# A change to a kernel

A Trainium2 kernel in Tile. Each change is traced through the code before it is run; then its result is given, and at the end why.

## The inputs

From the reference program:

~~~python
D_MODEL = 1024
BATCH = 1
SEQ = 512
DEPTH = 1
GRID_W = 64
CTX_LEN = 256
N_MIX_GROUPS = 4
D_GROUP = D_MODEL // N_MIX_GROUPS
D_MIX = N_MIX_GROUPS * D_GROUP
A_HEADS = 4
A_QK = 32
A_V = D_GROUP // A_HEADS
Q_BLOCK = 128
ROPE_BASE = 10000.0
B_HEADS = 4
B_DIM = D_GROUP // B_HEADS
WIN_R = 8
WIN_C = 16
POOL_SIZES = (2, 4, 8, 16)
POOL_CH = D_GROUP // len(POOL_SIZES)
HY_CH = D_GROUP
HY_ORDER = 2
HY_SHORT = 3
HY_BANDS = 16
HY_EMB = 1 + 2 * HY_BANDS
HY_HIDDEN = 64
HY_SIN_FREQ = 1.0
HY_MIN_DECAY = math.log(1e-2) / 1.5
HY_MAX_DECAY = math.log(1e-2) / 0.3
D_IN = 2 * A_HEADS * 2 * A_QK + A_HEADS * A_V + 3 * B_HEADS * B_DIM + D_GROUP + (HY_ORDER + 1) * HY_CH
N_EXPERTS = 16
N_EXPERT_GROUPS = 4
TOPK_GROUPS = 1
TOP_K = 2
D_EXPERT = 512
EPS = 1e-6
F32 = jnp.float32
DEPTH_2 = 2
N_META = 16
BLOCK = 128
META_PAD = BLOCK - N_META
RMS_EPS = 1e-6
NEG_INF = -1e30
LRU_WIDTH = D_MODEL // 2
LRU_HEADS = 8
LRU_BLOCK_W = LRU_WIDTH // LRU_HEADS
CONV_W = 4
LRU_C = 8.0
def setup_inputs(seed=0):
    out = dict(first_inputs(seed))
    for name, value in second_inputs(seed + 1).items():
        if name != "x":
            out[name + "_2"] = value
    return out
def setup_inputs(seed=0):
    import zlib
    import numpy as np
    out = dict(_drawn_inputs(seed))
    spreads = {}
    factors = {'a_lambda': 8.0,
     'b_rpb': 8.0,
     'mix_norm_ab_2': 3.708,
     'lru_b_a_2': 44.077,
     'lru_b_i_2': 32.54,
     'q_norm_2': 8.0,
     'k_norm_2': 8.0,
     'attn_sinks_2': 200.0,
     'mix_norm_ret_2': 75.863,
     'lru_conv_b_2': 4.927,
     'ffn_norm_2': 8.0}
    for name, (base, spread) in spreads.items():
        noise = np.random.default_rng([zlib.crc32(name.encode()), seed]).standard_normal(out[name].shape)
        drawn = base * np.exp(spread * noise) if base else spread * noise
        out[name] = jnp.asarray(drawn.astype(out[name].dtype))
    for name, factor in factors.items():
        out[name] = (out[name] * factor).astype(out[name].dtype)
    return out
~~~

## The kernel

This version passes the check below. Parts that the changes do not touch are left out, as marked.

~~~python
import itertools
import math
from contextlib import ExitStack
import numpy as np
import concourse.bass as bass
import concourse.tile as tile
from concourse import mybir
P = 128
def f32(a):
    return np.ascontiguousarray(a, dtype=np.float32)
SMALLS = [("ada_b", 48), ("n1g", 8), ("n2g", 8), ("fing", 8), ("pscale", 2), ("hsw", 18), ("hsb", 6),
          ("hskip", 4), ("subln", 1), ("fb1", 1), ("fb2", 1), ("rb", 16), ("alam", 128), ("mnab", 8),
# ... lines 13 to 95 left out
    wo = I["ab_w_out_2"][0]
# ... lines 97 to 242 left out
I32 = mybir.dt.int32
# ... lines 244 to 251 left out
class Bld:
# ... lines 253 to 258 left out
    def t(self, pool, shape, dt=F32, tag=None, bufs=None):
        kw = {}
        if bufs is not None:
            kw["bufs"] = bufs
        return pool.tile(shape, dt, name=self.nm(tag or "t"), tag=tag, **kw)
    def split(self, hi, lo, src, lo_eng=None, hi_eng=None):
# ... lines 265 to 269 left out
        self.last = i, (lo_eng or nc.vector).tensor_tensor(lo, src, hi.bitcast(F32), op=ALU.subtract)
    def new_raw(self, ring):
        tag, bufs = next(self.raws)
        return self.t(ring, [P, self.ringw], tag=tag, bufs=bufs)
    def new_hl(self, ring):
        i, bufs = next(self.hls)
        return [self.t(ring, [P, self.ringw], F32R, tag=t + i, bufs=bufs) for t in ("whi", "wlo")]
    def ring_of(self, ring, hl):
        self.ring, self.ringw = ring, 1024
        self.raws, self.hls = itertools.repeat(("raw", None)), itertools.repeat(("", hl))
# ... lines 280 to 293 left out
def load_split(b, ring, src, width=1024, lo_eng=None, raw=None):
    nc = b.nc
    if raw is None:
        raw = b.new_raw(ring)
    hi, lo = b.new_hl(ring)
    b.load = nc.sync.dma_start(raw[:, :width], src).ins
    b.split(hi[:, :width], lo[:, :width], raw[:, :width], lo_eng=lo_eng)
    return hi, lo
def block1_start(b, pool, ps):
    nc, tc, A = b.nc, b.tc, b.A
    sm, ident = b.smv, b.ident
    V, S_, G, T_ = nc.vector, nc.scalar, nc.gpsimd, nc.tensor
    ring = b.ring
# ... lines 307 to 313 left out
    for n, g in enumerate((0, 2, 1, 3)):
        pa = b.t(ps, [P, 512], tag="ada", bufs=2)
        for c in range(4):
            w = b.t(ring, [P, 1024], tag="raw")
# ... lines 318 to 342 left out
        V.tensor_scalar(xn[i], xn[i], r, None, op0=ALU.mult)
# ... lines 344 to 359 left out
    V, S_, G, T_ = nc.vector, nc.scalar, nc.gpsimd, nc.tensor
# ... lines 361 to 374 left out
    for w, src, dst, bias in ((w1, zT, h1, "fb1"), (w2, h1, h2[0:64], "fb2")):
# ... lines 376 to 412 left out
def hyena_spectra(b, pool, ps, sF, dF, sqa):
    nc, A = b.nc, b.A
    V, S_, T_ = nc.vector, nc.scalar, nc.tensor
# ... lines 416 to 430 left out
    for m, (src, dst) in enumerate(((sF, (0, 2)), (dF, (1,)))):
        w = []
        for kk in range(2):
            raw = b.t(b.ring, [P, 1024], tag="raw")
            nc.sync.dma_start(raw, A["dft"][2 * m + kk])
            tags = [["h3", "fsq", "fsa", "dec"][2 * kk + i] if m == 0 else "xin" for i in range(2)]
            hl = [b.t(pool, [P, 1024], F32R, tag=t_, bufs=6 if m else 1) for t_ in tags]
            b.split(hl[0], hl[1], raw)
# ... lines 439 to 444 left out
        if m == 0:
            raw = b.t(b.ring, [P, 1024], tag="raw")
            nc.sync.dma_start(raw[:, :512], A["dft"][5][:, :512])
            fx = b.t(pool, [P, 2, 512], F32R, tag="hw3")
            hi, lo = fx[:, 0], fx[:, 1]
            b.split(hi, lo, raw[:, :512])
# ... lines 451 to 455 left out
    V, S_, sm = b.nc.vector, b.nc.scalar, b.smv
# ... lines 457 to 461 left out
    V.tensor_scalar(s, e, 2.0, None, op0=ALU.add)
    V.reciprocal(s, s)
    V.tensor_tensor(s, s, e, op=ALU.mult)
    V.tensor_tensor(s2, s, s, op=ALU.mult)
    V.memset(acc, 1.0 / 19)
    for k in range(8, -1, -1):
        V.tensor_tensor(acc, acc, s2, op=ALU.mult)
        V.tensor_scalar(acc, acc, 1.0 / (2 * k + 1), None, op0=ALU.add)
    V.tensor_tensor(acc, acc, s, op=ALU.mult)
    V.tensor_scalar(y, y, 0.0, None, op0=ALU.max)
    V.scalar_tensor_tensor(sp8, acc, 2.0, y, op0=ALU.mult, op1=ALU.add)
    V.tensor_scalar(sp8, sp8, 8.0, None, op0=ALU.mult)
# ... lines 474 to 479 left out
def ada_rest(b):
# ... lines 481 to 485 left out
    raw = b.t(b.mixp, [P, 2, 1024], tag="mixAB")
    for k in range(32):
        w = raw[:, k % 2]
# ... lines 489 to 502 left out
def tm(b, vh, vl):
# ... lines 504 to 507 left out
    for c in range(2):
        hi, lo = load_split(b, b.ring, b.A["w_tm"][c])
# ... lines 510 to 555 left out
def block1_mix(b, dbg):
    nc, tc, A = b.nc, b.tc, b.A
    c0, sm, ident, pp = b.c0, b.smv, b.ident, b.pers1
    V, S_, G, T_ = nc.vector, nc.scalar, nc.gpsimd, nc.tensor
    ring = b.ring
# ... lines 561 to 566 left out
    with tc.tile_pool(name="start", bufs=1, reuse_waits="tile") as pool, \
            tc.tile_pool(name="psS", bufs=1, space=PSUM, reuse_waits="tile") as ps:
# ... lines 569 to 586 left out
        G.tensor_tensor(a, a, s, op=ALU.add)
        return a
    def q_A(g):
        qr = rope_q(fm(b, load_split(b, ring, A["w_fm"][g], lo_eng=G), hl, 512), 32.0 ** -0.5)
# ... lines 591 to 600 left out
    for g in range(2):
        w = load_split(b, ring, A["w_fm"][2 + g], lo_eng=G)
# ... lines 603 to 607 left out
    for g in range(2):
        w = load_split(b, ring, A["w_fm"][6 + g], lo_eng=G)
# ... lines 610 to 617 left out
    for g in range(2):
        w = load_split(b, ring, A["w_fm"][16 + g], lo_eng=G)
# ... lines 620 to 643 left out
    rawsel = b.t(ring, [P, 1024], tag="raw")
# ... lines 645 to 664 left out
        V.tensor_tensor(o_, o_, R, op=ALU.mult)
# ... lines 666 to 706 left out
    for j in (4, 5, 0, 1, 2, 3):
        ps = fm(b, load_split(b, ring, A["w_fm"][10 + j], lo_eng=G), hl, 512)
# ... lines 709 to 714 left out
    for g in range(2):
        ps = fm(b, load_split(b, ring, A["w_fm"][4 + g], lo_eng=G), hl, 512)
        q_ = [q[:, g].rearrange("p (c r) -> p c r", r=8) for q in qB]
        S_.activation(q_[0], by_column(ps), AF.Copy, scale=0.125)
        V.scalar_tensor_tensor(q_[1], by_column(ps), 0.125, q_[0].bitcast(F32), op0=ALU.mult, op1=ALU.subtract)
# ... lines 720 to 724 left out
def near(b, resB, xs, qB, kB, vB, mixAB, out_norm):
    nc, tc, A = b.nc, b.tc, b.A
    V, S_, G, T_ = nc.vector, nc.scalar, nc.gpsimd, nc.tensor
    with ExitStack() as es:
# ... lines 729 to 737 left out
        def table(h):
            bias = b.t(b.ring, [P, 1024], tag="raw")
# ... lines 740 to 743 left out
            for t in range(0, 4, 4 if h else 1):
                ts_ = slice(t, t + 4) if h else slice(t, t + 1)
                b.split(*[x[:, ts_] for x in bt], b3[:, ts_], lo_eng=G if h else None)
# ... lines 747 to 795 left out
        next(conv)
        due = 0
        def fill(t):
            nonlocal due
            due += t
            while due > 0:
                due -= next(conv, due)
# ... lines 803 to 816 left out
def pool_mix(b, pool, mixP):
    nc, A = b.nc, b.A
    S_, G = nc.scalar, nc.gpsimd
    ic = b.t(b.ring, [P, 1024], tag="raw")
    nc.sync.dma_start(ic, A["invcnt"])
    ic = ic.rearrange("p (a n) -> p a n", a=2)
    for i in range(2):
        ps = fm(b, load_split(b, b.ring, A["w_fm"][8 + i]), b.hl, 512)
# ... lines 825 to 839 left out
        for (o, src, w) in ((0, s1, sl), (64, s2, sh_)):
# ... lines 841 to 847 left out
def dft_split(b, pool):
    CS = []
    for m in range(2):
        d = b.t(pool, [P, 2, 4, 512], F32R, tag=f"CS{m}")
        for kk in range(2):
            raw = b.t(b.ring, [P, 1024], tag="raw")
            b.nc.sync.dma_start(raw, b.A["dft"][2 * m + kk])
            r2 = raw.rearrange("p (a n) -> p a n", a=2)
# ... lines 856 to 858 left out
def hyena_conv(b, pool, xs, CS):
    nc, tc, A = b.nc, b.tc, b.A
    sm, ident = b.smv, b.ident
    V, S_, G, T_ = nc.vector, nc.scalar, nc.gpsimd, nc.tensor
# ... lines 863 to 865 left out
    raw = b.t(b.ring, [P, 1024], tag="raw")
    nc.sync.dma_start(raw, A["dft"][4])
    FM = b.t(pool, [P, 2, 1024], F32R, tag="FM")
    b.split(FM[:, 0], FM[:, 1], raw)
    yield
    def longconv(src, order):
        vt = [b.t(pool, [P, 4, 256], F32R, tag=f"vt{i}") for i in range(2)]
        for t_ in range(4):
            ps = b.mm()
            for i in range(2):
                T_.transpose(ps[:, 128 * i:128 * i + 128], src[i][:, 128 * t_:128 * t_ + 128], ident)
            b.split(vt[0][:, t_], vt[1][:, t_], ps[:, :256])
            yield 0.3
        Y = [b.t(pool, [P, 4, 512], F32R, tag=f"Y{i}") for i in range(2)]
        for f in range(4):
            Kt = b.t(pool, [P, 768], tag="Kt", bufs=2)
            nc.sync.dma_start(Kt, b.Kd[order, f])
            ps = b.mm()
            for m in range(2):
                def lh(i, k):
                    if m == 1 and f == 0:
                        return FM[:, i, 128 * k:128 * k + 128]
                    return CS[m][:, i, k, 128 * f:128 * f + 128]
                b.mm3(ps[:, 256 * m:256 * m + 256], [(lh(0, k), lh(1, k), vt[0][:, k], vt[1][:, k]) for k in range(4)])
                yield 1.3
            t1, t2 = b.t(pool, [P, 512], tag="ct1", bufs=2), b.t(pool, [P, 512], tag="ct2")
            V.tensor_tensor(t1, ps, Kt[:, 0:512], op=ALU.mult)
            V.tensor_tensor(t2, ps, Kt[:, 256:768], op=ALU.mult)
            G.tensor_tensor(t1[:, :256], t1[:, :256], t1[:, 256:], op=ALU.subtract)
            G.tensor_tensor(t1[:, 256:], t2[:, :256], t2[:, 256:], op=ALU.add)
            b.split(Y[0][:, f], Y[1][:, f], t1)
        out = []
        for i in range(2):
            ps = b.mm()
            terms = []
            for m in range(2):
                for f in range(4):
                    r = [FM[:, j, 512:] if (m == 1 and f == 0) else CS[m][:, j, f] for j in range(2)]
                    w = slice(256 * m + 128 * i, 256 * m + 128 * i + 128)
                    terms.append((Y[0][:, f, w], Y[1][:, f, w], r[0], r[1]))
            for n in range(0, 8, 2):
                b.mm3(ps, terms[n:n + 2], n == 0, n == 6)
                yield 1.3
            t1 = b.t(pool, [P, 512], tag="ct1", bufs=2)
            V.scalar_tensor_tensor(t1, src[i], sm("hskip", 2 * order + i), ps, op0=ALU.mult, op1=ALU.add)
            out.append(t1)
        return out
    y = yield from longconv([xs[:, 4], xs[:, 5]], 0)
    for i in range(2):
        G.tensor_tensor(xs[:, i], xs[:, i], y[i], op=ALU.mult)
    y = yield from longconv([xs[:, 0], xs[:, 1]], 1)
    for i in range(2):
        G.tensor_tensor(xs[:, 2 + i], xs[:, 2 + i], y[i], op=ALU.mult)
RAW2, HL2 = 14, 5
# ... lines 920 to 926 stand in the diff
    return x
def block1_out(b, x2p, dbg):
    nc, tc, A = b.nc, b.tc, b.A
    c0, sm, ident, pp = b.c0, b.smv, b.ident, b.pers1
    V, S_, G, T_ = nc.vector, nc.scalar, nc.gpsimd, nc.tensor
    b.hl2d = b.t(b.dram, [512, 1024], tag="hl2d")
    b.yd = b.t(b.dram, [1024, 1024], tag="yd")
    b.tab = b.t(b.dram, [8192, 2], I32, tag="tab")
    with ExitStack() as es:
        pool = es.enter_context(tc.tile_pool(name="wo", bufs=1, reuse_waits="tile"))
        ps = es.enter_context(tc.tile_pool(name="psW", bufs=1, space=PSUM, reuse_waits="tile"))
        mm = lambda: b.t(ps, [P, 512], tag="wmm", bufs=2)
        sp = lambda: b.t(ps, [P, 512], tag="wsm", bufs=2)
        tp = lambda: b.t(ps, [P, 512], tag="wtp", bufs=2)
        mx = [None] * 8
        sp_ = lambda: b.t(b.sparep, [P, 2, 512], F32R, tag=next(b.spares))
        for ks, src, lo in (((4, 5), b.mixP, sp_), ((0, 1), b.mixAB[:, :2], sp_),
                            ((6, 7), b.mixH, lambda: b.t(b.mixp, [P, 2, 512], F32R, tag="mixP")),
                            ((2, 3), b.mixAB[:, 2:], lambda: b.t(b.mixp, [P, 6, 512], F32R, tag="xs")[:, 4:])):
            lo, hi = lo(), sp_()
            for i, k in enumerate(ks):
                mx[k] = hi[:, i], lo[:, i]
                b.split(*mx[k], src[:, i])
        xl2 = b.xl2 = b.t(x2p, [P, 8, 512], tag="xl2")
        zt = b.t(pool, [P, 64, 2], I32, tag="zt")
        G.memset(zt[:, :, 0], 4096)
        G.memset(zt[:, :, 1], 0)
        nc.gpsimd.dma_start(b.tab.rearrange("(p n) o -> p (n o)", p=P), zt.rearrange("p n o -> p (n o)"))
        ent = b.t(pp, [P, 4, 2, 2], I32, tag="ent")
        nc.gpsimd.dma_start(ent[:, :, :, 0], A["tokid"].rearrange("p (t j) -> p t j", j=2))
        rw = b.t(pool, [P, P], tag="rw")
        nc.gpsimd.dma_start(rw, A["rw"])
        g1, sh2, g2 = b.mod[:, 0:8], b.mod[:, 8:16], b.mod[:, 24:32]
        b.g2 = g2
        A2 = b.mod[:, 16:24]
        V.scalar_tensor_tensor(A2, A2, 1.0, sm("n2g"), op0=ALU.add, op1=ALU.mult)
        cps = sp()
        shrow = b.t(pool, [P, 1024], tag="shrow")
        for h in range(2):
            p2 = tp()
            for k in range(4 * h, 4 * h + 4):
                sb = b.t(pool, [P, P], tag="shb", bufs=4)
                V.tensor_scalar(sb, b.ones, sh2[:, k:k + 1], None, op0=ALU.mult)
                T_.matmul(cps[:, :16], sb, rw[:, 16 * k:16 * k + 16], start=k == 0, stop=k == 7)
                T_.matmul(p2[:, 128 * (k % 4):128 * (k % 4) + 128], sb, ident, start=True, stop=True)
            S_.copy(shrow[:, 512 * h:512 * h + 512], p2)
        c16 = b.t(pool, [P, 16], tag="c16")
# ... lines 974 to 981 stand in the diff
        u = b.t(pool, [P, 8, 512], tag="uT")
        ssq = b.t(pool, [P, 512], tag="ssq")
        lgp = b.t(ps, [P, 512], tag="lgp")
        for f in range(8):
            w = load_split(b, b.ring, A["w_out"][f])
            p_ = mm()
            b.mm3(p_, [(w[0][:, 128 * k:128 * k + 128], w[1][:, 128 * k:128 * k + 128], mx[k][0], mx[k][1])
                       for k in (4, 5, 0, 1, 2, 3, 6, 7)])
            xr = b.t(pool, [P, 512], tag="xr", bufs=2)
            nc.scalar.dma_start(xr, A["xT"][f])
            V.scalar_tensor_tensor(xl2[:, f], p_, g1[:, f:f + 1], xr, op0=ALU.mult, op1=ALU.add)
            act = S_.activation(u[:, f], xl2[:, f], AF.Copy, scale=A2[:, f:f + 1])
            T_.matmul(lgp[:16], rw[:, 16 * f:16 * f + 16], u[:, f], start=f == 0, stop=f == 7)
            if f == 0:
                S_.activation(ssq, xl2[:, f], AF.Square)
            else:
                s = b.t(pool, [P, 512], tag="sq", bufs=2)
                S_.activation(s, xl2[:, f], AF.Square)
                if f < 7:
                    G.tensor_tensor(ssq, ssq, s, op=ALU.add)
            if ZAT <= f < ZAT + 4:
                with tc.issue_after(act.ins):
                    nc.scalar.dma_start(b.yd[256 * (f - ZAT):256 * (f - ZAT) + 256].rearrange("(p a) (h n) -> p (a h) n", p=P, n=512),
                                        z.rearrange("p (o n) -> p o n", o=1).broadcast_to([P, 4, 512]))
        man = es.enter_context(tc.manual_schedule(engines={mybir.EngineType.PE}))
        p_ = sp()
        for t in range(4):
            ts_ = slice(128 * t, 128 * t + 128)
            T_.matmul(p_[:, t:t + 1], ssq[:, ts_], b.ones[:, 0:1], start=True, stop=False)
            T_.matmul(p_[:, t:t + 1], s[:, ts_], b.ones[:, 0:1], start=False, stop=True)
        r4 = b.rsqrt_small(pool, p_[:, :4], 4, 1 / 1024)
        lgs = b.t(pool, [P, 512], tag="z")[:16]
        S_.copy(lgs, lgp[:16])
        p_ = sp()
        for t in range(4):
            T_.transpose(p_[:, 16 * t:16 * t + 16], lgs[:, 128 * t:128 * t + 128], ident[:16, :16])
        q4 = lambda n, w=16, dt=F32: b.t(pool, [P, 4, w], dt, tag="q_" + n)
        bt = lambda a: a.broadcast_to([P, 4, 16])
        row = lambda a: a.rearrange("p (o n) -> p o n", o=1).broadcast_to([P, 4, 16])
        lg = q4("lg")
        for t in range(4):
            V.scalar_tensor_tensor(lg[:, t], p_[:, 16 * t:16 * t + 16], r4[:, t:t + 1], c16, op0=ALU.mult, op1=ALU.add)
        m, s = q4("m", 1), q4("s", 1)
        red = lambda o, i, op: V.tensor_reduce(o.rearrange("p a o -> p (a o)"), i, axis=X, op=op)
        red(m, lg, ALU.max)
        e, sco, sl = q4("e"), q4("sco"), q4("sl")
        V.tensor_tensor(e, lg, bt(m), op=ALU.subtract)
        ex = S_.activation(e, e, AF.Exp)
        hr = b.hr = b.t(b.mixp, [P, 2, 1024], tag="mixAB")
        rows = []
        for t in range(4):
            for h in range(2):
                p2 = (tp, mm)[h]()
                hs = slice(512 * h, 512 * h + 512)
                r = hr[:, t, hs] if t < 2 else b.t(pool, [P, 512], tag=("xr", "sq")[t - 2], bufs=2)
# ... lines 1037 to 1043 left out
                    with tc.issue_after(ex.ins):
                        nc.scalar.dma_start(*row_)
                rows = rows[-2:]
        red(s, e, ALU.add)
        V.reciprocal(s, s)
        V.tensor_tensor(sco, e, bt(s), op=ALU.mult)
        V.tensor_tensor(sl, sco, row(sm("rb")), op=ALU.add)
        v4 = sl.rearrange("p t (g a c) -> p (t g) a c", g=4, a=2)
        n16 = lambda n, w: b.t(pool, [P, 16, w], tag="g_" + n)
        M, mn, a1, a2, a3 = n16("M", 2), n16("mn", 2), n16("1", 1), n16("2", 1), n16("3", 1)
        V.tensor_tensor(M, v4[:, :, :, 0], v4[:, :, :, 1], op=ALU.max)
        V.tensor_tensor(mn, v4[:, :, :, 0], v4[:, :, :, 1], op=ALU.min)
        V.tensor_tensor(a1, M[:, :, 0:1], M[:, :, 1:2], op=ALU.max)
        V.tensor_tensor(a2, M[:, :, 0:1], M[:, :, 1:2], op=ALU.min)
        V.tensor_tensor(a3, mn[:, :, 0:1], mn[:, :, 1:2], op=ALU.max)
        V.tensor_tensor(a2, a2, a3, op=ALU.max)
        V.tensor_tensor(a1, a1, a2, op=ALU.add)
        g4 = a1.rearrange("p (t g) o -> p t (g o)", t=4)
        gm, gc = q4("gm", 1), q4("gc", 4)
        iog4 = c0("io16")[:, :4].rearrange("p (o n) -> p o n", o=1).broadcast_to([P, 4, 4])
        red(gm, g4, ALU.max)
        V.tensor_tensor(gc, g4, gm.broadcast_to([P, 4, 4]), op=ALU.is_lt)
        V.scalar_tensor_tensor(gc, gc, 100.0, iog4, op0=ALU.mult, op1=ALU.add)
        red(gm, gc, ALU.min)
        pen, cd = q4("pen"), q4("cd")
        V.tensor_tensor(pen, row(c0("iog")), bt(gm), op=ALU.not_equal)
        V.scalar_tensor_tensor(pen, pen, -1e30, sl, op0=ALU.mult, op1=ALU.add)
        io16 = row(c0("io16"))
        oh, ef, w2 = [], [], []
        for j in range(2):
            red(m, pen, ALU.max)
            V.tensor_tensor(cd, pen, bt(m), op=ALU.is_lt)
            V.scalar_tensor_tensor(cd, cd, 100.0, io16, op0=ALU.mult, op1=ALU.add)
            e_, o_, w_ = q4(f"ef{j}", 1), q4(f"oh{j}"), q4(f"w{j}", 1)
            red(e_, cd, ALU.min)
            V.tensor_tensor(o_, io16, bt(e_), op=ALU.is_equal)
            if j == 0:
                V.scalar_tensor_tensor(pen, o_, -3e30, pen, op0=ALU.mult, op1=ALU.add)
            oh.append(o_)
            ef.append(e_)
            w2.append(w_)
        At, Ac = q4("At"), q4("Ac")
        V.tensor_tensor(At, oh[0], oh[1], op=ALU.add)
        V.memset(Ac[:, 0], 0.0)
        for t in range(3):
            V.tensor_tensor(Ac[:, t + 1], Ac[:, t], At[:, t], op=ALU.add)
        pr = sp()
        T_.matmul(pr[:, :64], c0("U"), At.rearrange("p a n -> p (a n)"), start=True, stop=False)
        T_.matmul(pr[:, :64], b.ones, Ac.rearrange("p a n -> p (a n)"), start=False, stop=True)
        pr4 = pr[:, :64].rearrange("p (a n) -> p a n", a=4)
        for j in range(2):
            V.tensor_tensor(cd, sco, oh[j], op=ALU.mult)
            red(w2[j], cd, ALU.add)
        V.tensor_tensor(s, w2[0], w2[1], op=ALU.add)
# ... lines 1098 to 1106 stand in the diff
            for t in range(4):
                D = b.t(pool, [P, P], tag="shb", bufs=4)
                V.tensor_scalar(D, io, prs[:, t, e:e + 1], At[:, t, e:e + 1], op0=ALU.is_equal, op1=ALU.mult)
                T_.matmul(pv[:, :3], D, val[:, t, e], start=t == 0, stop=t == 3)
# ... lines 1111 to 1117 stand in the diff
        i16, cs = c0("io16"), b.t(pool, [P, 4, 16], tag="q_pen")
        cm, full, dist, cc, isf = cs[:, 0, 0:1], cs[:, 0, 1:2], cs[:, 0, 2:3], cs[:, 1, FIXED:], cs[:, 2]
        V.tensor_reduce(cm, pc[:, FIXED:16], axis=X, op=ALU.max)
        V.tensor_scalar(cc, pc[:, FIXED:16], cm, 100.0, op0=ALU.is_lt, op1=ALU.mult)
        V.tensor_tensor(cc, cc, i16[:, FIXED:], op=ALU.add)
        V.tensor_reduce(full, cc, axis=X, op=ALU.min)
        V.tensor_scalar(isf, i16, full, None, op0=ALU.is_equal)
        V.tensor_scalar(dist, full, -1.0, float(TWO), op0=ALU.mult, op1=ALU.add)
        perm = b.perm = b.t(pp, [P, 16], tag="perm")
        V.scalar_tensor_tensor(perm, isf, dist, i16, op0=ALU.mult, op1=ALU.add)
        V.tensor_tensor(perm[:, TWO:TWO + 1], perm[:, TWO:TWO + 1], dist, op=ALU.subtract)
        b.permi = b.t(pp, [P, 16], I32, tag="permi")
        V.tensor_copy(b.permi, perm)
        wn = ent.bitcast(F32)
        rk8, ef8 = [b.t(pool, [P, 4, 2], tag="q8" + n) for n in "re"]
        ridx = b.t(pp, [P, 4, 2], I32, tag="ridx")
        for j in range(2):
            V.tensor_tensor(wn[:, :, j, 1:2], w2[j], s, op=ALU.mult)
            for o_, r_ in ((rk8, prs), (ef8, row(perm))):
                V.tensor_tensor(cd, r_, oh[j], op=ALU.mult)
                V.tensor_reduce(o_[:, :, j], cd, axis=X, op=ALU.add)
        V.scalar_tensor_tensor(ridx, rk8, 16.0, ef8, op0=ALU.mult, op1=ALU.add)
        st = []
        for t in range(4):
            for j in range(2):
                d = G.indirect_dma_start(out=b.tab, out_offset=bass.IndirectOffsetOnAxis(ap=ridx[:, t, j:j + 1], axis=0),
                                         in_=ent[:, t, j], in_offset=None)
                for o in st:
                    tc.declare_no_dep(d.ins, o.ins, reason="every pair of token and expert has its own entry")
                st.append(d)
        fl = b.fl = b.t(pp, [P, 48], tag="fl")
        for k in range(3):
            V.tensor_scalar(fl[:, 16 * k:16 * k + 16], pc[:, :16], 128.0 * (k + 1), None, op0=ALU.is_gt)
        V.scalar_tensor_tensor(fl[:, :16], isf, 0.0, fl[:, :16], op0=ALU.is_equal, op1=ALU.mult)
        pos = b.pos = b.t(pp, [P, 48], tag="pos")
        V.tensor_tensor_scan(pos, b.ones[:, :48], fl, 0.0, op0=ALU.mult, op1=ALU.add)
        b.nex = b.t(pp, [P, 1], I32, tag="nex")
        V.tensor_copy(b.nex, pos[:, 47:48])
        if dbg is not None and "xl2" in dbg:
            nc.sync.dma_start(dbg["xl2"].rearrange("(f p) n -> p f n", p=P), xl2)
def first_early(b):
    nc = b.nc
    V, S_, G = nc.vector, nc.scalar, nc.gpsimd
    t = lambda n, *w: b.t(b.x2p, [P, *w], tag="f_" + n)
    fing, mnab = b.smv("fing"), b.smv("mnab")
    gn, w, sw, e2 = t("gn", 8), t("w", 8), t("sw", 8), t("e2", 1)
    V.tensor_tensor(gn, fing, mnab, op=ALU.mult)
    V.tensor_tensor(w, fing, fing, op=ALU.mult)
    V.tensor_scalar(w, w, EPS, None, op0=ALU.add)
    G.tensor_tensor(sw, w, b.mhalf, op=ALU.pow)
    V.tensor_tensor(sw, w, sw, op=ALU.mult)
    V.memset(e2, EPS * EPS)
    hm, xm, ssm = t("hm", 8, 16), t("xm", 8, 16), t("ssm", 16)
    nc.gpsimd.dma_start(hm, b.A["metaT"].rearrange("p (f n) -> p f n", f=8))
    G.tensor_tensor(xm, hm, hm, op=ALU.mult)
# ... lines 1173 to 1175 left out
def block1_moe(b, dbg):
    nc, tc, A = b.nc, b.tc, b.A
    c0, sm, ident, pp = b.c0, b.smv, b.ident, b.pers1
    V, S_, G, T_ = nc.vector, nc.scalar, nc.gpsimd, nc.tensor
    def turned(pool, ps, xe):
        xh, xl = b.t(pool, [P, 8, P], F32R, tag="xh", bufs=2), b.t(pool, [P, 8, P], F32R, tag="xlo", bufs=2)
        for h in range(2):
            p2 = b.t(ps, [P, 512], tag="tp", bufs=2)
            for j in range(4):
                f = 4 * h + j
                T_.transpose(p2[:, 128 * j:128 * j + 128], xe[:, 128 * f:128 * f + 128], ident)
# ... lines 1187 to 1195 left out
            T_.matmul(acc, xl[:, k], hi[:, w], start=False, stop=k == 7)
    def gate(pool, hh):
        hs = b.t(pool, [P, 512], tag="hs", bufs=2)
        S_.activation(hs, hh[0], AF.Silu)
        V.tensor_tensor(hs, hs, hh[1], op=ALU.mult)
        return hs
    def turned_h(pool, ps, hs):
        p2 = b.t(ps, [P, 512], tag="tp", bufs=2)
        for j in range(4):
            T_.transpose(p2[:, 128 * j:128 * j + 128], hs[:, 128 * j:128 * j + 128], ident)
        th, tl = b.t(pool, [P, 4, P], F32R, tag="th", bufs=2), b.t(pool, [P, 4, P], F32R, tag="tlo", bufs=2)
        b.split(th, tl, p2.rearrange("p (a n) -> p a n", a=4))
        return th, tl
    def down(x, acc, k, w, halves):
        for x_, w_ in ((x[0], w[0]), (x[0], w[1]), (x[1], w[0])):
            for h in halves:
                T_.matmul(acc[h], x_[:, k], w_[:, 512 * h:512 * h + 512], start=k == 0 and x_ is x[0] and w_ is w[0],
                          stop=k == 3 and x_ is x[1])
    def put(pool, acc, ent):
        y = b.t(pool, [P, 1024], tag="yo", bufs=2)
        for h in range(2):
            S_.activation(y[:, 512 * h:512 * h + 512], acc[h], AF.Copy, scale=ent[:, 1:2].bitcast(F32))
        G.indirect_dma_start(out=b.yd, out_offset=bass.IndirectOffsetOnAxis(ap=ent[:, 0:1], axis=0), in_=y,
                             in_offset=None, bounds_check=1023, oob_is_err=False)
    def expert(pool, ps, xe, gid, ent, weights, keep=None, halves=False):
        x = turned(pool, ps, xe)
        yield
        hh = [b.t(ps, [P, 512], tag="gu", bufs=4) for _ in range(2)]
        for i in range(8):
            up(x, hh, i, weights(i))
            if i in (0, 1, 4):
                yield
        hs = gate(pool, hh)
        if halves:
            for f in range(EARLY):
                place(b, b.t(ps, [P, 512], tag="gu", bufs=4), f, kept)
        yield
        x = turned_h(pool, ps, hs)
        yield
        acc = [b.t(ps, [P, 512], tag="y", bufs=2) for _ in range(2)]
        if halves:
            ws = [weights(8 + k) for k in range(4)]
            for h in range(2):
                for k in range(4):
                    down(x, acc, k, ws[k], (h,))
            b.ys = fetch()
        else:
            for k in range(4):
                down(x, acc, k, weights(8 + k), (0, 1))
        if keep is None:
            put(pool, acc, ent)
            yield
            return
        yh, yl, oh = keep()
# ... lines 1250 to 1256 stand in the diff
            V.scalar_tensor_tensor(yl[:, hs_], acc[h], g, yh[:, hs_].bitcast(F32), op0=ALU.mult, op1=ALU.subtract)
        yield
    def expert2(pool, ps, xes, ents, weights):
        x = [turned(pool, ps, xes[0])]
        yield
        x.append(turned(pool, ps, xes[1]))
        hh = [[b.t(ps, [P, 512], tag="gu", bufs=4) for _ in range(2)] for _ in range(2)]
        for i in range(5):
            w = weights(i)
            for j in range(2):
                up(x[j], hh[j], i, w)
            if i in (0, 1, 4):
                yield
        ws = [weights(i) for i in range(5, 8)]
        hs = []
        for j in range(2):
            for i in range(5, 8):
                up(x[j], hh[j], i, ws[i - 5])
            hs.append(gate(pool, hh[j]))
        yield
        x = [turned_h(pool, ps, h) for h in hs]
        yield
        ws = [weights(8 + k) for k in range(4)]
        for j in range(2):
            acc = [b.t(ps, [P, 512], tag="y", bufs=2) for _ in range(2)]
            for hv in (((0,), (1,)), ((0, 1),))[j]:
                for k in range(4):
                    down(x[j], acc, k, ws[k], hv)
            put(pool, acc, ents[j])
        yield
    def run(jobs):
        now = None
        for job in itertools.chain(jobs, [None]):
            nxt = job and job()
            for n in (now, nxt, now, nxt, now, nxt, now):
                if n:
                    next(n)
            now = nxt
    def fetch():
        ys, y1s = [[b.new_raw(ring) for _ in range(n)] for n in (4, 2)]
        for t in range(4):
            y1 = y1s[t % 2]
            with tc.issue_after(b.load):
                for j, y in enumerate((ys[t], y1)):
                    nc.sync.dma_start(y, b.yd[512 * j + 128 * t:512 * j + 128 * t + 128])
            G.tensor_tensor(ys[t], ys[t], y1, op=ALU.add)
        return ys
    def collect(ps, ys, f):
        p2 = b.t(ps, [P, 512], tag="tp", bufs=2)
        for t in range(4):
            T_.transpose(p2[:, 128 * t:128 * t + 128], ys[t][:, 128 * f:128 * f + 128], ident)
        V.scalar_tensor_tensor(b.xl2[:, f], p2, b.g2[:, f:f + 1], b.xl2[:, f], op0=ALU.mult, op1=ALU.add)
    def fetch_ids(gid, code):
        f = b.t(b.pers1, [P, 16], I32, tag="gidf", bufs=2)[:, :gid.shape[1]]
        G.tensor_scalar(f, code, 512.0, -512.0, op0=ALU.is_ge, op1=ALU.mult)
        G.tensor_tensor(gid, f, code, op=ALU.add)
    def extra(pool, ps, xe, j, raw, keep):
        sj = b.t(pool, [P, 48], tag="x_s", bufs=2)
        V.scalar_tensor_tensor(sj, b.pos, float(j + 1), b.fl, op0=ALU.is_equal, op1=ALU.mult)
# ... lines 1316 to 1324 left out
        ri = b.t(pool, [P, 1], I32, tag="x_ri", bufs=2)
        V.scalar_tensor_tensor(ri, eq[:, 1:2], 2048.0, a, op0=ALU.mult, op1=ALU.add)
        wb = b.t(pool, [P, 1], tag="x_wb", bufs=2)
        V.scalar_tensor_tensor(wb, eq[:, 0:1], 1536.0, c0("pcol"), op0=ALU.mult, op1=ALU.add)
        wi = b.t(pool, [P, 12], I32, tag="x_wi", bufs=2)
        V.tensor_scalar(wi, c0("io16")[:, :12], 128.0, wb, op0=ALU.mult, op1=ALU.add)
        ent = b.t(pool, [P, 2], I32, tag="x_ids", bufs=2)
        G.indirect_dma_start(out=ent, out_offset=None, in_=b.tab, in_offset=bass.IndirectOffsetOnAxis(ap=ri, axis=0))
        gid = b.t(pool, [P, 1], I32, tag="x_gid", bufs=2)
        fetch_ids(gid, ent[:, 0:1])
        V.tensor_reduce(eq[:, 2:3], sj, axis=X, op=ALU.add)
        V.tensor_tensor(ent.bitcast(F32)[:, 1:2], ent.bitcast(F32)[:, 1:2], eq[:, 2:3], op=ALU.mult)
        def weights(c):
            w = raw()
            hi, lo = b.new_hl(ring)
            G.indirect_dma_start(out=w, out_offset=None, in_=A["moe"],
                                 in_offset=bass.IndirectOffsetOnAxis(ap=wi[:, c:c + 1], axis=0))
            b.split(hi, lo, w)
            return hi, lo
        return expert(pool, ps, gather(b, xe, gid), gid, ent, weights, keep)
    first_early(b)
    ring = b.ring2
    with ExitStack() as ph:
        pool = ph.enter_context(tc.tile_pool(name="moe", bufs=1, reuse_waits="tile"))
        ps = ph.enter_context(tc.tile_pool(name="psM", bufs=2, space=PSUM, reuse_waits="tile"))
        for t_, n, w in (("tok1", 1, 512), ("hs", 2, 512), ("th", 2, 512), ("tlo", 2, 512), ("yo", 2, 1024), ("xh", 2, 1024), ("xlo", 2, 1024)):
            b.t(pool, [P, w], tag=t_, bufs=n)
        b.tok1 = b.t(pool, [P, 512], tag="tok1")
        V.tensor_tensor_scan(b.tok1, b.ones[:, 0:1].broadcast_to([P, 512]), b.ones[:, 0:1].broadcast_to([P, 512]), -1.0,
                             op0=ALU.mult, op1=ALU.add)
        ents = b.t(pool, [P, 17, 2], I32, tag="ents")
        tab = lambda j: b.tab[2048 * j:2048 * j + 2048].rearrange("(p e) o -> p e o", e=16)
        nc.gpsimd.dma_start(ents[:, :16], tab(0))
        nc.gpsimd.dma_start(ents[:, 16], tab(1)[:, TWO])
        gids = b.t(pool, [P, 17], I32, tag="gids")
        fetch_ids(gids[:, :16], ents[:, :16, 0])
        fetch_ids(gids[:, 16:], ents[:, 16:, 0])
        xs = b.t(b.mixp, [P, 3, 1024], tag="xs")
        mixP = b.t(b.mixp, [P, 1024], tag="mixP")
        spare = lambda: b.t(b.sparep, [P, 1024], tag=next(b.spares))
        fromring = lambda: b.new_raw(ring)
        slots = itertools.cycle([fromring] * RAW2 + [lambda: mixP, lambda: xs[:, 0], lambda: xs[:, 1], lambda: xs[:, 2]]
                                + [spare] * SPARE)
        raw = lambda: next(slots)()
        moe = A["moe"].rearrange("(e c p) n -> e c p n", c=12, p=P)
        job = lambda e: (gids[:, e:e + 1], ents[:, e])
        def chunks_of(e):
            at = []
            def chunk(c):
                if e < FIXED:
                    return moe[e, c]
                if not at:
                    with tc.issue_after(b.load):
                        at.append(nc.values_load(b.permi[0:1, e:e + 1], engines=(mybir.EngineType.SP,), min_val=FIXED, max_val=15))
# ... lines 1379 to 1400 stand in the diff
                y = b.t(b.mixp, [P, 2, 1024], F32R, tag="xs")
                o_ = b.t(ring, [P, 2, 512], F32R, tag=next(b.raws)[0])
                ohs.extend([o_[:, 0], o_[:, 1]])
            else:
                y = b.t(b.mixp, [P, 2, 1024], F32R, tag="mixAB")
            kept.append((y[:, 0], y[:, 1], ohs[e - 14]))
            return kept[-1]
        kept, ohs = [], []
        order = iter([lambda: mixP] + [spare] * SPARE + [fromring] * 5)
        with tc.manual_schedule(engines={mybir.EngineType.PE}):
            run([lambda e=e: plain(e) for e in range(14)] + [lambda e=e: last(e) for e in (14, 15)])
        with tc.issue_after(b.load):
            n = nc.values_load(b.nex[0:1, 0:1], min_val=0, max_val=6)
        with tc.If(n > 0):
            xe, two = b.t(b.sparep, [P, 1024], tag=f"sp{SPARE - 1}"), itertools.cycle([fromring() for _ in range(2)])
            for j in range(6):
                kx = [b.t(pool, [P, 1024], F32R, tag="yo", bufs=2) for _ in range(2)] + [b.t(pool, [P, 512], F32R, tag="hs", bufs=2)]
                for _ in extra(pool, ps, xe, j, lambda: next(two), lambda: kx):
                    pass
                for f in range(8):
                    place(b, b.t(ps, [P, 512], tag="y", bufs=2), f, [kx])
        with tc.manual_schedule(engines={mybir.EngineType.PE}):
            for f in range(8):
                place(b, b.t(ps, [P, 512], tag="gu", bufs=4), f, kept[1:] if f < EARLY else kept)
            for f in range(8):
                collect(ps, b.ys, f)
def place(b, ps, f, kept):
    fs = slice(128 * f, 128 * f + 128)
    ys = [(y, oh) for yh, yl, oh in kept for y in (yh, yl)]
    for i, (y, oh) in enumerate(ys):
        b.nc.tensor.matmul(ps, y[:, fs], oh, start=i == 0, stop=i == len(ys) - 1)
    b.nc.vector.scalar_tensor_tensor(b.xl2[:, f], ps, b.g2[:, f:f + 1], b.xl2[:, f], op0=ALU.mult, op1=ALU.add)
def block1(b, es, dbg):
    tc = b.tc
    b.dram = es.enter_context(tc.tile_pool(name="dram", bufs=1, space=DRAM))
    right = ExitStack()
    b.pers1 = right.enter_context(tc.tile_pool(name="pers1", bufs=1, side="right", reuse_waits="tile"))
    with ExitStack() as ph:
        b.mixp = ph.enter_context(tc.tile_pool(name="mixp", bufs=1, reuse_waits="tile"))
        with tc.tile_pool(name="psA", bufs=1, space=PSUM) as psA, tc.tile_pool(name="ring1", bufs=3) as ring1:
            b.ring_of(ring1, 2)
            b.mm = lambda: b.t(psA, [P, 512], tag="mm", bufs=2)
            block1_mix(b, dbg)
        x2p = b.x2p = right.enter_context(tc.tile_pool(name="xl2p", bufs=1, side="right", reuse_waits="tile"))
        b.sparep = ph.enter_context(tc.tile_pool(name="sparep", bufs=1, reuse_waits="tile"))
        with tc.tile_pool(name="ring2", bufs=1, side="right", reuse_waits="tile") as b.ring2:
            b.spares = itertools.cycle([f"sp{i}" for i in range(SPARE)])
            for _ in range(SPARE):
                b.t(b.sparep, [P, 1024], tag=next(b.spares))
            raws, hls = [f"raw{i}" for i in range(RAW2)], [str(i) for i in range(HL2)]
            pairs = [t + i for i in hls for t in ("whi", "wlo")]
            for t in raws[:5] + pairs[:4] + raws[5:] + pairs[4:]:
                b.t(b.ring2, [P, 1024], tag=t)
            b.ring = b.ring2
            b.raws, b.hls = [itertools.cycle([(t, 1) for t in x]) for x in (raws, hls)]
            block1_out(b, x2p, dbg)
# ... lines 1457 to 1461 left out
class Blk2:
    def __init__(self, b, ring, xp, ps):
        self.b, self.nc, self.tc, self.ring, self.xp, self.ps = b, b.nc, b.tc, ring, xp, ps
# ... lines 1465 to 1469 left out
    def cyc(self, *banks):
        it = itertools.cycle(banks)
        return lambda: self.bank(next(it))
# ... lines 1473 to 1499 left out
        V, S_, G, T_ = nc.vector, nc.scalar, nc.gpsimd, nc.tensor
# ... lines 1501 to 1529 left out
        V, S_, G, T_ = nc.vector, nc.scalar, nc.gpsimd, nc.tensor
# ... lines 1531 to 1580 left out
class Wino:
# ... lines 1582 to 1588 left out
        V, G = nc.vector, nc.gpsimd
# ... lines 1590 to 1601 left out
    def pair(self):
        pool, tag = next(self.slots)
# ... lines 1604 to 1610 left out
    def fetches(self, jobs):
        b = self.B.b
        nc = b.nc
        def new():
            pool, tag = next(self.raws)
# ... lines 1616 to 1629 left out
        for job in jobs:
            if len(job.shape) == 2:
                yield plain, job
            else:
                yield plain, job[0]
                yield sums, job
    def units(self, jobs):
        b, nc = self.B.b, self.B.nc
        V, S_ = nc.vector, nc.scalar
# ... lines 1639 to 1676 left out
        for job in jobs:
            while len(self.got) < i + (1 if len(job.shape) == 2 else 2):
                self.tick()
            if len(job.shape) == 2:
                n = job.shape[1]
# ... lines 1682 to 1693 left out
    def fetch(self):
        b = self.B.b
        while self.next_f is not None:
# ... lines 1697 to 1703 left out
            if len(src.shape) == 3:
                step = r
                r = next(step)
                self.steps.append(step)
            self.got.append(r)
            self.next_f = next(self.src_f, None)
    def tick(self):
        for s in list(self.steps):
            if next(s, self) is self:
                self.steps.remove(s)
        self.fetch()
    def half(self):
        b, nc = self.B.b, self.B.nc
        src = next(self.src_h, None)
# ... lines 1718 to 1732 left out
    def begin(self, jobs, ahead):
# ... lines 1734 to 1736 left out
        for job in jobs:
            self.pairs += [False] if len(job.shape) == 2 else [True, True]
        self.src_h = iter([job[1][:, 512:] for job in jobs if len(job.shape) == 3])
        self.src_f = self.fetches(jobs)
        self.next_f = next(self.src_f)
        self.src = self.units(jobs)
# ... lines 1743 to 1749 left out
    def more(self):
        w = next(self.src, None)
# ... lines 1752 to 1754 left out
    def run(self, xo, put, norm, last):
        B, b, nc, W = self.B, self.B.b, self.B.nc, self.W
        V, S_ = nc.vector, nc.scalar
# ... lines 1758 to 1775 left out
        for job in jobs:
# ... lines 1777 to 1780 left out
            if len(job.shape) == 2:
                nk = job.shape[1] // P
# ... lines 1783 to 1802 left out
                for ac in acc:
                    for _ in range(4):
                        tick()
                    f = put.order[len(put.done) % 8]
# ... lines 1807 to 1855 left out
class Swiglu:
    def __init__(self, B, layer, cuts):
        self.B, self.layer, self.cuts, self.es, self.jobs = B, layer, cuts, ExitStack(), []
    def early(self):
        B, tc, es = self.B, self.B.tc, self.es
        b = B.b
        S_, G = b.nc.scalar, b.nc.gpsimd
# ... lines 1863 to 1868 left out
        wn = self.wn = Wino(B, pg, W, self.cuts, [(pg, "F0"), (pg, "F1")] + [(B.ring, "")] * 3,
                            [(pg, "rawF")] + [(B.ring, "raw")] * 3, b.hT)
# ... lines 1871 to 1882 left out
        for f in FORDER:
# ... lines 1884 to 1893 left out
            next(gens[f % 4])
        pt.__exit__(None, None, None)
        wn.early_pool = pg
    def run(self):
        B, tc, es, layer, cuts, a, wn = self.B, self.B.tc, self.es, self.layer, self.cuts, self.a, self.wn
        b = B.b
        V, S_, G, T_ = b.nc.vector, b.nc.scalar, b.nc.gpsimd, b.nc.tensor
# ... lines 1901 to 1913 left out
        def put(g, u, bank, ready):
            i = next(n)
            f = i % 8
            gf, uf = [k.rearrange("p a n -> p (a n)") for k in (g, u)]
            G.tensor_tensor(gf, gf, R, op=ALU.mult)
            yield
            S_.activation(gf, gf, AF.Silu)
            yield
            G.tensor_tensor(gf, gf, R, op=ALU.mult)
# ... lines 1923 to 1936 left out
        put.done, put.order = [], range(8)
# ... lines 1938 to 1940 left out
def lru(B, pool, x, R, mixh, mixl, banks):
    b, nc, A = B.b, B.nc, B.b.A
    sm = b.smv
    V, S_, G, T_ = nc.vector, nc.scalar, nc.gpsimd, nc.tensor
    hb = b.hb
    lg = b.t(B.ring, [P, b.ringw], tag="raw").rearrange("p (a n) -> p a n", a=8)
# ... lines 1947 to 1950 left out
    for j in range(4):
# ... lines 1952 to 1955 left out
        w_ = load_split(b, B.ring, A["ab_in"][j], lo_eng=G)
# ... lines 1957 to 1963 left out
        w_ = load_split(b, B.ring, A["ab_in"][4 + j], lo_eng=G)
# ... lines 1965 to 1973 left out
        V.scalar_tensor_tensor(c_, c_, 1.0, xc, op0=ALU.add, op1=ALU.mult)
# ... lines 1975 to 1980 left out
        G.tensor_tensor(u, u, z, op=ALU.mult)
        S_.activation(u, u, AF.Tanh)
        V.scalar_tensor_tensor(z, u, 1.0, z, op0=ALU.add, op1=ALU.mult)
        S_.activation(l, a, AF.Square)
        V.scalar_tensor_tensor(t, l, 1.0, t, op0=ALU.add, op1=ALU.mult)
# ... lines 1986 to 1989 left out
        G.tensor_tensor(c_, c_, t, op=ALU.mult)
        V.tensor_tensor_scan(l, a, c_, 0.0, op0=ALU.mult, op1=ALU.add)
        V.scalar_tensor_tensor(z, z, 0.5, l, op0=ALU.mult, op1=ALU.mult)
        b.split(mixh[:, j], mixl[:, j], z)
        yield
def swa_in(B, pool, x, R, pre, lin, pn, sw, step):
    b, nc, A = B.b, B.nc, B.b.A
    c0, sm, ident = b.c0, b.smv, b.ident
    V, S_, G, T_ = nc.vector, nc.scalar, nc.gpsimd, nc.tensor
# ... lines 1999 to 2017 left out
    for t in range(5):
        u_ = b.t(pool, [P, NT], tag=f"u{t}")
        ps = pre[t] if t < len(pre) else B.lin(load_split(b, B.ring, A["ab_in"][7 + t]), x, HV, acc=lin)
# ... lines 2021 to 2031 left out
        next(res)
        step()
    w_ = load_split(b, B.ring, A["ab_v"][0])
# ... lines 2035 to 2043 left out
    next(res)
# ... lines 2045 to 2066 left out
        V.tensor_tensor(kx[g][1][own], k, kx[g][0][own].bitcast(F32), op=ALU.subtract)
# ... lines 2068 to 2074 left out
def swa(B, pool, qkv, mixh, mixl, sw, st, sm_, so, step):
    b, nc = B.b, B.nc
    c0, sm, ident = b.c0, b.smv, b.ident
    V, S_, G, T_ = nc.vector, nc.scalar, nc.gpsimd, nc.tensor
# ... lines 2079 to 2105 left out
        V.tensor_tensor(m3, m3, snk, op=ALU.max)
        V.tensor_tensor(s3, s3, m3.broadcast_to([16, 8, 16]), op=ALU.subtract)
        V.tensor_tensor(e3, snk, m3, op=ALU.subtract)
# ... lines 2109 to 2111 left out
        V.tensor_tensor(z3, z3, e3, op=ALU.add)
        V.reciprocal(z3, z3)
        V.tensor_tensor(s3, s3, z3.broadcast_to([16, 8, 16]), op=ALU.mult)
# ... lines 2115 to 2125 left out
    for j in range(4):
# ... lines 2127 to 2131 left out
        for g in range(2):
            o, hd = 64 * g, j + 4 * g
            pt = b.t(pool, [P, 896], tag="pt", bufs=2)
            pmt = next(turn)
# ... lines 2136 to 2180 left out
def mixer_ab(B, nxt):
# ... lines 2182 to 2184 left out
    with ExitStack() as es:
# ... lines 2186 to 2190 left out
        with tc.manual_schedule(engines={mybir.EngineType.PE}):
            ws = [load_split(b, B.ring, A["ab_in"][j], lo_eng=nc.gpsimd) for j in (12, 8, 9)]
# ... lines 2193 to 2200 left out
        def step():
            if next(n) in LRU_AT:
                next(lg)
# ... lines 2204 to 2208 left out
        def out(o, i, f):
            acc = abo[0] if o == 0 and i < 4 else abo[1]
            w = load_split(b, B.ring, A["ab_out"][f, :, 512 * o:512 * o + 512], 512)
# ... lines 2212 to 2220 left out
def mixer_ret(B, nxt):
# ... lines 2222 to 2224 left out
    V, S_, G, T_ = nc.vector, nc.scalar, nc.gpsimd, nc.tensor
    with ExitStack() as es:
        work = ExitStack()
        py = es.enter_context(tc.tile_pool(name="rety", bufs=1, reuse_waits="tile"))
# ... lines 2229 to 2250 left out
        for hh in range(2):
            yh, yl = [b.t(py, [P, 8, 512], F32R, tag=f"ry{i}") for i in range(2)]
            for h2 in range(2):
# ... lines 2254 to 2256 left out
                tm_ = b.t(B.ring, [P, b.ringw], tag="raw")[:96, :512]
                nc.scalar.dma_start(tm_, A["toepm"][h])
                def rot(j0, cuts, scale, dst, off):
                    p1 = B.lin(load_split(b, B.ring, A["ret_qk"][j0]), x, cuts)
                    p2 = B.lin(load_split(b, B.ring, A["ret_qk"][j0 + 1]), x, cuts)
# ... lines 2262 to 2278 left out
                for c in range(4):
                    w = load_split(b, B.ring, A["ret_v"][4 * h + c])
# ... lines 2281 to 2339 left out
                for vt in range(4):
                    g = B.lin(load_split(b, B.ring, A["ret_g"][4 * h + vt]), x, LV)[0]
# ... lines 2342 to 2349 left out
            for f in FORDER:
                w = load_split(b, B.ring, A["ret_out"][8 * hh + f])
# ... lines 2352 to 2355 left out
def block2(b, out, dbg):
    nc, tc = b.nc, b.tc
    with tc.tile_pool(name="hres", bufs=1, reuse_waits="tile") as hp, \
            tc.tile_pool(name="ring3", bufs=3, reuse_waits="tile") as ring, \
            tc.tile_pool(name="x", bufs=1, reuse_waits="tile") as xp, \
            tc.tile_pool(name="ps2", bufs=1, space=PSUM, reuse_waits="tile") as ps:
# ... lines 2362 to 2371 left out
def build(tc, A, coff, out, dbg=None):
    nc = tc.nc
    b = Bld(tc, A, coff)
    with ExitStack() as es:
        pp = b.persist = es.enter_context(tc.tile_pool(name="persist", bufs=1))
# ... lines 2377 to 2403 left out
~~~

## The check

Each version is built for the chip and then run in the instruction-level simulator with its race detector on. The run must end, and the outputs must be finite and agree with the reference within bounds. A version can fail by a data race, a semaphore race, a deadlock, NaN or inf, wrong values, a read of memory that it has not written, or a refusal by the build. The simulator fills memory that was never written with NaN and refuses most reads of bytes that still belong to an earlier tile. Tile gives a tile its slot at its first write; tiles of one tag take their slots in the order in which the code first writes them, while other ready work may be reordered; a deadlock over slots is found when the kernel is built.

## Change 1, to the kernel above

~~~diff
--- before.py
+++ after.py
@@ -920,7 +920,6 @@
 ZAT = 2
 SPARE, EARLY = 6, 2
 TWO, FIXED = 9, 3
-ONPOOL = 2, 5, 9, 11
 def gather(b, x, gid):
     b.nc.gpsimd.indirect_dma_start(out=x, out_offset=None, in_=b.hl2d, in_offset=bass.IndirectOffsetOnAxis(ap=gid, axis=0),
                                    bounds_check=511, oob_is_err=False)
@@ -974,8 +973,8 @@
         S_.copy(c16, cps[:, :16])
         io = b.t(pool, [P, P], tag="io")
         V.tensor_tensor_scan(io, b.ones, b.ones, -1.0, op0=ALU.mult, op1=ALU.add)
-        val = b.t(pool, [P, 4, 2, 3], tag="val")
-        for e in range(2):
+        val = b.t(pool, [P, 4, FIXED, 3], tag="val")
+        for e in range(FIXED):
             V.tensor_scalar(val[:, :, e, 0], c0("tok"), -4096.0, None, op0=ALU.add)
         z = b.t(pool, [P, 512], tag="z")
         G.memset(z, 0.0)
@@ -1098,9 +1097,10 @@
         V.reciprocal(s, s)
         prs = b.t(pool, [P, 4, 16], tag="prs")
         V.tensor_copy(prs, pr4)
-        b.ent01 = [b.t(x2p, [P, 2], I32, tag=f"ent{e}") for e in range(2)]
-        b.gid01 = [b.t(x2p, [P, 1], I32, tag=f"gid{e}") for e in range(2)]
-        for e in range(2):
+        eg = b.t(x2p, [P, FIXED, 3], I32, tag="eg")
+        b.ent01, b.gid01 = [eg[:, e, :2] for e in range(FIXED)], [eg[:, e, 2:] for e in range(FIXED)]
+        b.x01 = [b.hr[:, 0], b.hr[:, 1], b.t(b.sparep, [P, 1024], tag=f"sp{SPARE - 1}")]
+        for e in range(FIXED):
             V.scalar_tensor_tensor(val[:, :, e, 1], oh[1][:, :, e], 512.0, val[:, :, e, 0], op0=ALU.mult, op1=ALU.add)
             V.tensor_tensor(val[:, :, e, 2], sco[:, :, e], s.rearrange("p a o -> p (a o)"), op=ALU.mult)
             pv = sp()
@@ -1111,7 +1111,7 @@
             V.tensor_scalar(b.gid01[e], pv[:, 0:1], 4096.0, None, op0=ALU.add)
             V.tensor_scalar(b.ent01[e][:, 0:1], pv[:, 1:2], 4096.0, None, op0=ALU.add)
             V.tensor_copy(b.ent01[e].bitcast(F32)[:, 1:2], pv[:, 2:3])
-            gather(b, b.hr[:, e], b.gid01[e])
+            gather(b, b.x01[e], b.gid01[e])
         V.tensor_tensor(Ac[:, 3], Ac[:, 3], At[:, 3], op=ALU.add)
         pc = sp()
         T_.matmul(pc[:, :16], b.ones, Ac[:, 3], start=True, stop=True)
@@ -1250,7 +1250,7 @@
         g = ent[:, 1:2].bitcast(F32)
         gf = b.t(b.x2p, [P, 1], tag="gf", bufs=2)
         G.tensor_copy(gf, gid)
-        G.tensor_scalar(oh, b.tok1, gf, None, op0=ALU.is_equal)
+        V.tensor_scalar(oh, b.tok1, gf, None, op0=ALU.is_equal)
         for h in range(2):
             hs_ = slice(512 * h, 512 * h + 512)
             S_.activation(yh[:, hs_], acc[h], AF.Copy, scale=g)
@@ -1379,22 +1379,22 @@
                 return moe[bass.ds(at[0], 1), c].rearrange("e p n -> (e p) n")
             return chunk
         def plain(e):
-            gid, ent = (b.gid01[e], b.ent01[e]) if e < 2 else job(e)
-            xe = b.hr[:, e % 2]
+            gid, ent = (b.gid01[e], b.ent01[e]) if e < FIXED else job(e)
+            xe = b.x01[e] if e < FIXED else b.hr[:, (e - FIXED) % 2]
             src = chunks_of(e)
-            if e > 1:
+            if e >= FIXED:
                 gather(b, xe, gid)
-            weights = lambda c: load_split(b, ring, src(c), lo_eng=G if e > 1 and c in ONPOOL else None, raw=raw())
+            weights = lambda c: load_split(b, ring, src(c), raw=raw())
             if e != TWO:
                 return expert(pool, ps, xe, gid, ent, weights)
             x2 = raw()
             gather(b, x2, gids[:, 16:])
             return expert2(pool, ps, (xe, x2), (ent, ents[:, 16]), weights)
         def last(e):
-            src, xe = chunks_of(e), b.hr[:, e % 2]
+            src, xe = chunks_of(e), b.hr[:, (e - FIXED) % 2]
             gather(b, xe, job(e)[0])
             def weights(c):
-                return load_split(b, ring, src(c), lo_eng=G if e == 14 and c in ONPOOL[:2] else None, raw=raw() if e == 14 else next(order)())
+                return load_split(b, ring, src(c), raw=raw() if e == 14 else next(order)())
             return expert(pool, ps, xe, *job(e), weights, lambda: keep(e), e == 15)
         def keep(e):
             if e == 14:
~~~

### Trace

1. The diff, hunk by hunk.
   - `ONPOOL` goes.
   - `val` grows from `[P, 4, 2, 3]` to `[P, 4, FIXED, 3]`, FIXED = 3, and its fill loop runs e = 0..2.
   - Four small x2p tiles become one `eg` `[P, 3, 3]` I32. `b.x01` lists `hr[:, 0]`, `hr[:, 1]` and a new tile of tag `sp5` in `sparep`. The routing loop takes a third trip.
   - `gather` now writes `b.x01[e]`.
   - The `oh` compare moves from G to V.
   - `plain` and `last` use `x01` for e < 3 and `hr[:, (e - FIXED) % 2]` after that; the low-half splits lose their GpSimd option.

2. `ONPOOL` removal. Its printed uses were in `plain` and `last`, and both are rewritten. `load_split(..., lo_eng=None)` reaches `(lo_eng or nc.vector).tensor_tensor(lo, src, hi.bitcast(F32), ...)`. That is a VectorE subtract of two SBUF tiles, all 128 partitions from partition 0, so both inputs start in one quadrant. Legal.

3. `val` third column. `val[:, :, 2, 0]` is filled from `c0("tok")`, `[..., 1]` from `oh[1][:, :, 2]`, and `[..., 2]` from `sco[:, :, 2]` times `s`. All three are written before `T_.matmul(pv[:, :3], D, val[:, t, e], ...)` with e = 2. At that point `s` is the reciprocal of `w2[0] + w2[1]`, the factor the table gets from `wn[:, :, j, 1:2] = w2[j] * s`. The tile grows from 96 to 144 bytes per partition, while four x2p tags become one of 36 bytes; growth is small.

4. PSUM on the third trip. `pv = sp()` draws tag `wsm`, bufs=2. The order is pr, pv0, pv1, pv2, pc. pv1 reuses pr's slot after `V.tensor_copy(prs, pr4)`; pv2 reuses pv0's after its three VectorE reads; pc follows pv1. Could PE, in manual order, stall for ever? Each slot is freed by a VectorE read that depends only on earlier matmuls, so no cycle. Each pv group opens with `start=t == 0` and closes with `stop=t == 3`. D rotates over `shb`, bufs=4, and each is freed by its own matmul.

5. `eg` views. `gid01[e]` is `eg[:, e, 2:]`, shape [P, 1], byte 12e + 8; `ent01[e]` is `eg[:, e, :2]`, shape [P, 2], byte 12e. Every start is a multiple of 4, which meets the Trainium skill's SBUF rule on operand start alignment. Column 2 is written by `V.tensor_scalar(b.gid01[e], ...)`, column 0 by the next line, column 1 through `bitcast(F32)[:, 1:2]`. All nine words are written before `gather` or `put` reads them. The e = 1 writes touch bytes disjoint from those gather 0 reads; a coarser dependency would only point back in code order.

6. Does expert 2 stand at position 2? `cc = pc[:, FIXED:16]` picks `full` among 3..15, and the swap is with TWO = 9, so perm[2] = 2. `chunks_of(2)` already reads `moe[2, c]` because e < FIXED. The direct lists rank tokens with `prs` against `io` = 0..127, matching table rows 0..127. Unfilled rows give 0 + 4096 in both the id and the code. Overflow past 128 still enters through `fl`. Values agree.

7. The earlier owner of `sp5`. In block1 the loop draws sp0..sp5, so the cycle is back at sp0. In block1_out the draws are: ks (4,5) lo sp0, hi sp1; (0,1) lo sp2, hi sp3; (6,7) hi sp4; (2,3) hi sp5. So sp5 holds the high half of mx[2] and mx[3], last read by the `w_out` matmuls at f = 7. Gather 2 is later in code and its tile takes the slot only after that release. The PE matmuls do not depend on gather 2. No cycle, and Tile generates the wait.

8. Next owner of `sp5`: could a weight load take it before expert 2 has read it? `slots` is 14 ring draws, mixP, three xs, then sp0..sp5, so draw 24 is sp5. Counting draws in `run`: job 0 alone takes turned, up0, up1 = 2. With now=0, nxt=1: up 2-4 (5), turned(1), up 5-7 (8), up0 of 1 (9), turned_h, up1 of 1 (10), down of 0 (14). With now=1, nxt=2: up 2-4 (17), turned(2), up 5-7 (20), up0 of 2 (21), turned_h, up1 of 2 (22), down of 1 takes 23..26. Draw 24 is expert 1's down k=1, after turned(2) in code.

9. That ordering decides deadlock. PE is in manual code order, so turned(2) precedes the down matmul that needs draw 24. Turned(2) needs gather 2, two `tp` banks and an `xh`/`xlo` pair freed by expert 0's up matmuls, all earlier. PE work ahead of it needs draws 1..17 only. The draw-24 load may hold back later loads on SP, but none of those is needed by turned(2). The suspicion closes at `for n in (now, nxt, now, nxt, now, nxt, now)`.

10. Rows that gather 2 skips. Id 4096 exceeds `bounds_check=511` with `oob_is_err=False`, so unfilled rows of the new sp5 tile receive no data. Is reading them refused? The old bytes are finite mx halves, not NaN. The same situation arises in the passing version at `x2 = raw(); gather(b, x2, gids[:, 16:])`: a fresh ring tile whose gather has holes unless expert position 9 holds at least 256 tokens. The Trainium skill does not say how a partly skipped gather is accounted, but that passing run makes it likely that the checker accepts such a tile where, as here, only the transposes in `turned` read it. The transposed rows stay separate columns of xh, and each output row depends on its own row alone. `put` drops code 4096 at `bounds_check=1023`, so stale rows reach no output.

11. `hr` rotation. Experts 0 and 1 read hr[0] and hr[1]; 3 → 0, 4 → 1, 9 → 0, 13 → 0, 14 → 1, 15 → 0. Gather 3 is issued by `job()` when now=2; turned(0) came long before. Gather 15 reuses hr[0] after turned(13). The middle trip, gather 11 into hr[0], follows both `turned` calls of expert2 at 9. Keep(15) takes tag `mixAB` after the `down` of expert 15, past every hr read.

12. Later sp5 draws. The explicit tag does not advance `b.spares`, so the cycles and `order` for e = 15 are unchanged. The `If` block's `xe` is a later sp5 tile again, written after the weights there.

13. The `oh` compare. `V.tensor_scalar(oh, b.tok1, gf, ...)` reads SBUF fp32 and a [P,1] fp32 scalar and writes F32R, as VectorE already does in `split`. `gf` comes from GpSimd, a cross-engine edge that Tile makes. `oh` is written before `place`.

14. Weighing. No fault is certain. The riskiest access is the sp5 gather target: its slot handover closes by the draw count in step 8, and its skipped rows by the x2 evidence and the bounds in `put`. Residual risk lies in the left-out lines. The forecast is a pass.

Verdict before the run: it passes the check (chance of passing: 88 in 100).

### Result

The version passed the check. It also gave the right result on a Trainium2 chip.

## Why change 1 passed

A near version was refused by the build:

~~~text
ValueError: Not enough space for pool "wo" with 39.4375 kb per partition, max_allocated=0 in MemoryType.SB. There was 39.3125 kb per partition left
  Pool allocated at kernel.py:935
  line 2401, in kernel: build(tc, A, coff, out)
  line 2375, in build: with ExitStack() as es:
~~~

From that version to this one:

~~~diff
--- before.py
+++ after.py
@@ -1098,6 +1098,6 @@
         prs = b.t(pool, [P, 4, 16], tag="prs")
         V.tensor_copy(prs, pr4)
-        b.ent01 = [b.t(x2p, [P, 2], I32, tag=f"ent{e}") for e in range(FIXED)]
-        b.gid01 = [b.t(x2p, [P, 1], I32, tag=f"gid{e}") for e in range(FIXED)]
+        eg = b.t(x2p, [P, FIXED, 3], I32, tag="eg")
+        b.ent01, b.gid01 = [eg[:, e, :2] for e in range(FIXED)], [eg[:, e, 2:] for e in range(FIXED)]
         b.x01 = [b.hr[:, 0], b.hr[:, 1], b.t(b.sparep, [P, 1024], tag=f"sp{SPARE - 1}")]
         for e in range(FIXED):
~~~

Space was the place closest to breaking. The near version fails while reserving pool "wo": 39.4375 − 39.3125 = 0.125 kb, or 128 bytes per partition. The two versions differ only in how the x2p entries are declared.

The deciding rule is the allocator's: an SBUF tile is padded to a multiple of 32 bytes per partition. It comes from the builder's rules and the message's arithmetic matches it.

Six tiles tagged `ent{e}` and `gid{e}`, of 8 or 4 bytes each, take 6 × 32 = 192. The one tile `eg = b.t(x2p, [P, FIXED, 3], I32, tag="eg")` holds 36 bytes and takes 64. The saving is 192 − 64 = 128, exactly the shortage, so "wo" then fits, as the pass shows, and by this count with nothing left.

Against the kernel before the change, x2p goes from four tiles, 128 bytes, to 64. `val` in "wo" goes from 96 bytes to 144, padded to 160. The two changes, −64 and +64, cancel. The third gather target costs no space, because tag `sp5` already exists in `sparep`.

The reuse of that slot also holds. Manual PE order puts the transposes of expert 2 before the `down` matmul of expert 1 that needs weight draw 24, the first draw to take `sp5` again.

The trace in hindsight. The forecast was right, but the tightest margin was not weighed. Step 3 noted "four x2p tags become one of 36 bytes; growth is small" and stopped at raw sizes. With padding, x2p falls by 64 bytes and "wo" rises by 64, so the net is zero, and step 14 named the `sp5` gather as the riskiest access instead.

Steps 8 and 9 recount correctly: 14 + 1 + 3 + 6 draws make `sp5` draw 24, which is `down` k=1 of expert 1. Step 10 rested on an inference from the `x2` gather; the pass shows that the checker accepts gather 2 with whatever rows it skipped in that run; how many those were is not printed. The run on the chip gave the right result.

To carry over. When small per-expert tiles are added or merged in a nearly full SBUF, round each tile up to a multiple of 32 bytes per partition and sum the change over all the pools that share the space, since packing several into one tile can decide whether a later pool fits.
